# A change to a kernel

A Trainium2 kernel in raw Bass. Each change is traced through the code before it is run; then its result is given, and at the end why.

## The inputs

From the reference program:

~~~python
D_MODEL = 1024
BATCH = 1
SEQ = 512
DEPTH = 2
DEC_BATCH = 1
DEC_SEQ = 1024
PAST_LEN = 128
GRID_W = 64
BLOCK = 128
HEAD_DIM = 64
CONV_DIM = D_MODEL // 2
CONV_WIDTH = 31
WIN_HEADS = (D_MODEL // 2) // HEAD_DIM
WIN_KV_HEADS = 2
WINDOW = 128
ROT_DIM_B = HEAD_DIM // 4
ROPE_THETA_B = 500000.0
AX_HEADS = D_MODEL // HEAD_DIM
AX_KV_HEADS = 4
ROPE_THETA_C = 10000.0
N_EXPERTS = 16
D_EXPERT = D_MODEL
CAPACITY_FACTOR = 2
ALPHA = (2 * DEPTH) ** 0.25
BETA = (8 * DEPTH) ** -0.25
N_EVEN = (DEPTH + 1) // 2
N_ODD = DEPTH // 2
AB_Q = WIN_HEADS * HEAD_DIM
AB_KV = WIN_KV_HEADS * HEAD_DIM
AB_IN = 2 * CONV_DIM + AB_Q + 2 * AB_KV
C_Q = AX_HEADS * HEAD_DIM
C_KV = AX_KV_HEADS * HEAD_DIM
C_IN = C_Q + 2 * C_KV
LN_EPS = 1e-5
RMS_EPS = 1e-6
kernel_name = 'hybrid_conv_window_axial_ec_encoder'
_drawn_inputs = setup_inputs
def setup_inputs(seed: int = 0) -> dict:
    key = jax.random.key(seed)
    ks = jax.random.split(key, 24)
    nrm = jax.random.normal
    f32 = jnp.float32
    d = D_MODEL
    return {
        'x_prompt': nrm(ks[0], (BATCH, SEQ, d), f32),
        'x_sample': nrm(ks[1], (DEC_BATCH, DEC_SEQ, d), f32),
        'ab_w_in': nrm(ks[2], (N_EVEN, d, AB_IN), f32) * d ** -0.5,
        'ab_conv_w': nrm(ks[3], (N_EVEN, CONV_WIDTH, CONV_DIM), f32) * CONV_WIDTH ** -0.5,
        'ab_conv_b': nrm(ks[4], (N_EVEN, CONV_DIM), f32) * 0.02,
        'ab_conv_ln_g': 1.0 + 0.02 * nrm(ks[5], (N_EVEN, CONV_DIM), f32),
        'ab_conv_ln_b': 0.02 * nrm(ks[6], (N_EVEN, CONV_DIM), f32),
        'ab_sink': nrm(ks[7], (N_EVEN, WIN_HEADS), f32),
        'ab_w_out': nrm(ks[8], (N_EVEN, CONV_DIM + AB_Q, d), f32) * (CONV_DIM + AB_Q) ** -0.5 * BETA,
        'c_w_in': nrm(ks[9], (N_ODD, d, C_IN), f32) * d ** -0.5,
        'c_q_norm': 1.0 + 0.02 * nrm(ks[10], (N_ODD, HEAD_DIM), f32),
        'c_k_norm': 1.0 + 0.02 * nrm(ks[11], (N_ODD, HEAD_DIM), f32),
        'c_w_out': nrm(ks[12], (N_ODD, C_Q, d), f32) * C_Q ** -0.5 * BETA,
        'ln1_g': 1.0 + 0.02 * nrm(ks[13], (DEPTH, d), f32),
        'ln1_b': 0.02 * nrm(ks[14], (DEPTH, d), f32),
        'moe_router': nrm(ks[15], (DEPTH, d, N_EXPERTS), f32) * d ** -0.5,
        'moe_w_gate': nrm(ks[16], (DEPTH, N_EXPERTS, d, D_EXPERT), f32) * d ** -0.5,
        'moe_w_up': nrm(ks[17], (DEPTH, N_EXPERTS, d, D_EXPERT), f32) * d ** -0.5,
        'moe_w_down': nrm(ks[18], (DEPTH, N_EXPERTS, D_EXPERT, d), f32) * D_EXPERT ** -0.5 * BETA,
        'ln2_g': 1.0 + 0.02 * nrm(ks[19], (DEPTH, d), f32),
        'ln2_b': 0.02 * nrm(ks[20], (DEPTH, d), f32),
    }
def setup_inputs(seed=0):
    import zlib
    import numpy as np
    out = dict(_drawn_inputs(seed))
    spreads = {}
    factors = {'ab_conv_b': 8.0,
     'ab_conv_ln_g': 8.0,
     'ab_conv_ln_b': 8.0,
     'ab_sink': 45.566,
     'c_q_norm': 8.0,
     'c_k_norm': 8.0}
    for name, (base, spread) in spreads.items():
        noise = np.random.default_rng([zlib.crc32(name.encode()), seed]).standard_normal(out[name].shape)
        drawn = base * np.exp(spread * noise) if base else spread * noise
        out[name] = __import__('jax').numpy.asarray(drawn.astype(out[name].dtype))
    for name, factor in factors.items():
        out[name] = (out[name] * factor).astype(out[name].dtype)
    return out
~~~

## The kernel

This version passes the check below. Parts that the changes do not touch are left out, as marked.

~~~python
from contextlib import ExitStack, contextmanager
import numpy as np
import concourse.bass as bass
from concourse import mybir
P = 128
D = 1024
KD = D // P
SEQ = (512, 1024)
GROUP_TILES = tuple(s // P for s in SEQ)
GROUP_FIRST = (0, GROUP_TILES[0])
TILES = sum(GROUP_TILES)
TOK = TILES * P
HALF = 512
DEPTH = 2
DH = 64
CONV = 512
CT = CONV // P
TAPS = 31
WIN_H, WIN_KV = 8, 2
WIN_Q, WIN_KVD = WIN_H * DH, WIN_KV * DH
AB_IN = 2 * CONV + WIN_Q + 2 * WIN_KVD
ROT = DH // 4
AX_H, AX_KV = 16, 4
AX_Q, AX_KVD = AX_H * DH, AX_KV * DH
C_IN = AX_Q + 2 * AX_KVD
GRID_W = 64
EXPERTS = 16
CAP = tuple(2 * s // EXPERTS for s in SEQ)
SLOTS = sum(CAP)
ALPHA = (2 * DEPTH) ** 0.25
SCALE = DH ** -0.5
LN_EPS = 1e-5
RMS_EPS = 1e-6
MASKED = -1.0e30
PROMPT_ROW = 64
SEGMENT_ROW = 32
SEGMENT = tuple(n // 2 for n in SEQ)
STRIP = 32
PICK_ROWS = PROMPT_ROW + SEGMENT_ROW + EXPERTS
# ... lines 40 to 46 stand in the diff
ALU = mybir.AluOpType
ACT = mybir.ActivationFunctionType
AX = mybir.AxisListType
class Steps:
    def __init__(self, eng, sem):
        self.eng, self.sem, self.base, self.here = eng, sem, 0, 0
    def add(self, instruction):
        instruction.then_inc(self.sem, 1)
        self.here += 1
        return self.base + self.here
    def settle(self):
        self.eng.wait_ge(self.sem, self.base + self.here)
    def link(self, instruction):
        self.add(instruction)
        self.settle()
    @contextmanager
    def loop(self, turns, each):
        start = self.base + self.here
        with self.eng.Fori(0, turns) as i:
            self.base, self.here = start + i * each, 0
            yield i
            assert self.here == each, (self.here, each)
        self.base, self.here = start + turns * each, 0
class Tile:
    def __init__(self, i, n):
        self.t, self.pair, self.slot = i * 2 + n, i + n // 2, n % 2
        self.i, self.n = i, n
    def next(self, by=1):
        return Tile(self.i, self.n + by)
def tile_steps(loop, step):
    step(Tile(0, 0), True, True, False, False)
    step(Tile(0, 1), True, True, True, False)
    with loop as i:
        step(Tile(i, 2), True, True, True, True)
        step(Tile(i, 3), True, True, True, True)
    step(Tile(0, TILES - 2), True, True, True, True)
    step(Tile(0, TILES - 1), True, False, True, True)
    step(Tile(0, TILES), False, False, True, True)
    step(Tile(0, TILES + 1), False, False, False, True)
class Core:
    def __init__(self, nc):
        self.nc, self.count, self.stack, self.sems = nc, 0, None, None
    @contextmanager
    def stage(self):
        outer = self.stack, self.sems
        self.sems = []
        with ExitStack() as self.stack:
            yield
            if self.sems:
                self.nc.clear_and_free_semaphores(self.sems)
                self.nc.all_engine_barrier()
        self.stack, self.sems = outer
    def sb(self, name, shape, dt=F32):
        self.count += 1
        return self.stack.enter_context(self.nc.sbuf_tensor(f"{name}_{self.count}", shape, dt))
    def ps(self, name, cols):
        self.count += 1
        return self.stack.enter_context(self.nc.psum_tensor(f"{name}_{self.count}", [P, cols], F32))
    def sem(self, name):
        self.count += 1
        self.sems.append(self.nc.alloc_semaphore(f"{name}_{self.count}"))
        return self.sems[-1]
    def block(self):
        return self.nc.Block()
def next_address(nc):
    return -(-nc.sbuf_base // 32) * 32
def row_broadcast(vector, parts=P):
    return vector.rearrange("(o n) -> o n", o=1).to_broadcast([parts, vector.shape[0]])
def layer_norm_rows(nc, steps, row, out, stats, mv, gain, shift, var_ready, rstd_ready, tile):
    n = row.shape[1] // HALF
    for h in range(n):
        steps.add(nc.vector.bn_stats(stats[:, 6 * h:6 * h + 6], row[:, h * HALF:(h + 1) * HALF]))
    steps.settle()
    nc.vector.memset(mv[:, 2:3], 0.0)
    steps.link(nc.vector.bn_aggr(mv[:, 0:2], stats[:, 0:6 * n]))
    nc.vector.tensor_scalar(mv[:, 2:3], mv[:, 1:2], LN_EPS, None, ALU.add).then_inc(var_ready, 1)
    steps.eng.wait_ge(rstd_ready, tile + 1)
    steps.link(nc.vector.tensor_scalar(out, row, mv[:, 0:1], mv[:, 3:4], ALU.subtract, ALU.mult))
    if shift is None:
        return nc.vector.tensor_tensor(out, out, gain, ALU.mult)
# ... lines 127 to 130 left out
def tap_reach(part, step):
    g = 0 if part[0] < SEQ[0] else 1
    a, b = GROUP_FIRST[g] * P, (GROUP_FIRST[g] + GROUP_TILES[g]) * P
# ... lines 134 to 145 left out
def project_conv_window(c, m, glu, keys, values, cat, taps, conv_b, under_picks, under_cat):
# ... lines 147 to 151 left out
    with c.stage():
# ... lines 153 to 167 left out
        conv = cat[:, 0:CT, :]
        xT_ps, ug_ps, qkv_ps, q_ps, g_ps = c.ps("xT_ps", 1024), c.ps("ug_ps", 1024), c.ps("qkv_ps", 1024), c.ps("q_ps", WIN_Q), c.ps("g_ps", CONV)
        ident_in, taps_in, x_in = c.sem("ident_in"), c.sem("taps_in"), [c.sem("x_in0"), c.sem("x_in1")]
        qkv_in, ug_in = [c.sem(f"qkv_in{k}") for k in range(KD)], [c.sem(f"ug_in{k}") for k in range(KD)]
        qkv_high, qkv_low, ug_high, ug_low = (c.sem(n) for n in ("qkv_high", "qkv_low", "ug_high", "ug_low"))
        xT_done, xh_ready, xl_ready, qkv_done, copied, rotated, qkT_done, qT_ready, k_ready, q_stored = (
            c.sem(n) for n in ("xT_done", "xh_ready", "xl_ready", "qkv_done", "copied", "rotated", "qkT_done", "qT_ready", "k_ready", "q_stored"))
        ug_done, sig_ready, gl_ready, gT_done, glu_ready, dve, tapped, cleared = (
            c.sem(n) for n in ("ug_done", "sig_ready", "gl_ready", "gT_done", "glu_ready", "dve", "tapped", "cleared"))
# ... lines 177 to 180 left out
        with c.block() as block:
# ... lines 182 to 306 left out
            def _(v):
                s = Steps(v, dve)
                done = [0]
                def low_x(t):
                    v.wait_ge(xh_ready, t + 1)
                    nc.vector.tensor_tensor(xl[:, t % 2, :], xT_ps[:], xh[:, t % 2, :].bitcast(F32), ALU.subtract).then_inc(xl_ready, 1)
                def low_ug(k):
                    v.wait_ge(ug_high, k + 1)
                    nc.vector.tensor_tensor(wl[:, k, ug_cols], raw_ug[:, k % 6, :], wh[:, k, ug_cols].bitcast(F32), ALU.subtract).then_inc(ug_low, 1)
# ... lines 316 to 343 left out
                for k in range(KD):
                    v.wait_ge(qkv_high, k + 1)
                    nc.vector.tensor_tensor(wl[:, k, kv_cols], raw_qkv[:, k, :], wh[:, k, kv_cols].bitcast(F32), ALU.subtract).then_inc(qkv_low, 1)
# ... lines 347 to 363 left out
def window_and_taps(c, m, keys, values, glu, cat, taps, conv_b, early, left):
# ... lines 365 to 370 left out
    with c.stage():
# ... lines 372 to 380 left out
        conv = cat[:, 0:CT, :]
        loaded, q_in, weights_in = c.sem("loaded"), [c.sem(f"q_in{u}") for u in range(RING)], c.sem("weights_in")
        scores, masked, bias, expd, inverse, normed, pT_done, pT_act, o_done, oT_out, dve, tapped = (
            c.sem(n) for n in ("scores", "masked", "bias", "expd", "inverse", "normed", "pT_done", "pT_act", "o_done",
# ... lines 385 to 390 left out
        with c.block() as block:
# ... lines 392 to 499 left out
            def _(act):
# ... lines 501 to 517 left out
                def out(t):
                    act.wait_ge(o_done, 2 * t + 2)
                    nc.scalar.activation(cat[:, CT:2 * CT, t * P:(t + 1) * P], o_ps[:].rearrange("p (c n) -> p c n", c=CT), ACT.Copy).then_inc(oT_out, 1)
# ... lines 521 to 529 left out
def norm_channels(c, m, cat, early, wh, wl):
    nc = c.nc
    PAIRS, AHEAD = TILES // 2, 4
    with c.stage():
# ... lines 534 to 538 left out
        ident_in, par_in, const, dve = c.sem("ident_in"), c.sem("par_in"), c.sem("const"), c.sem("dve")
        turned, var_ready, rstd_ready, bias_ready, normed, returned, cat_ready = (
            c.sem(n) for n in ("turned", "var_ready", "rstd_ready", "bias_ready", "normed", "returned", "cat_ready"))
        w_high, w_low = c.sem("w_high"), c.sem("w_low")
        def as_raw(k, view):
            return view.rearrange("p (j n) -> p j n", n=early[k].shape[2])
        with c.block() as block:
# ... lines 546 to 551 left out
            def _(pool):
                pool.memset(half[:], -0.5).then_inc(const, 1)
                pool.wait_ge(const, 1)
                for t in range(TILES):
                    pool.wait_ge(var_ready, t + 1)
                    pool.tensor_tensor(mv[:, t % AHEAD, 3:4], mv[:, t % AHEAD, 2:3], half[:], ALU.pow).then_inc(rstd_ready, 1)
            @block.tensor
            def _(pe):
                def turn(t):
                    if t >= AHEAD:
                        pe.wait_ge(normed, t - AHEAD + 1)
                    for ct in range(CT):
                        last = nc.tensor.transpose(f_ps[t % AHEAD][:, ct * P:(ct + 1) * P], cat[:, ct, t * P:(t + 1) * P], ident[:])
# ... lines 565 to 582 left out
            def _(v):
                s = Steps(v, dve)
                def measure(t):
# ... lines 586 to 591 left out
                    nc.vector.tensor_scalar(of[:, 2:3], of[:, 1:2], LN_EPS, None, ALU.add).then_inc(var_ready, 1)
# ... lines 593 to 596 left out
                def low(k):
                    v.wait_ge(w_high, k + 1)
                    nc.vector.tensor_tensor(as_raw(k, wl[:, k, :]), early[k], as_raw(k, wh[:, k, :]).bitcast(F32), ALU.subtract).then_inc(w_low, 1)
                measure(0)
                measure(1)
                for t in range(TILES):
# ... lines 603 to 605 left out
                    if t >= TILES - KD:
                        low(t - (TILES - KD))
                v.wait_ge(w_low, KD)
            @block.scalar
            def _(act):
# ... lines 611 to 613 left out
                    if t >= 2:
                        act.wait_ge(returned, t - 1)
                    nc.scalar.activation(row[:, t % 2, :], f_ps[t % AHEAD][:], ACT.Identity, bias=of[:, 4:5], scale=of[:, 3:4]).then_inc(normed, 1)
                def silu(pair):
                    act.wait_ge(returned, 2 * pair + 2)
                    for ct in range(CT):
                        last = nc.scalar.activation(cat[:, ct, pair * 2 * P:(pair + 1) * 2 * P], b_ps[pair % 2][:, ct * 2 * P:(ct + 1) * 2 * P], ACT.Silu,
                                                    bias=par[:, 1, ct:ct + 1], scale=par[:, 0, ct:ct + 1])
                    last.then_inc(cat_ready, 1)
                def high(k):
                    nc.scalar.activation(as_raw(k, wh[:, k, :]), early[k], ACT.Copy).then_inc(w_high, 1)
                high(0)
                high(1)
                for t in range(TILES):
                    normalise(t)
                    if t < KD - 2:
                        high(t + 2)
                    if t == 0:
                        act.wait_ge(par_in, 32)
                    if t >= 3 and t % 2:
                        silu((t - 3) // 2)
                silu(PAIRS - 1)
                act.wait_ge(cat_ready, PAIRS)
def out_weight_rows(m, layer, k):
    w_out = m["ab_w_out"][0] if layer == 0 else m["c_w_out"][0]
    heads = [2 * k + side if layer == 0 and k < CT else k // 4 * 8 + side * 4 + k % 4 for side in range(2)]
    return [w_out[head * DH:(head + 1) * DH, :] for head in heads]
def early_weight(keys, k):
    return keys[:, 2 * k:2 * k + 2, 0:SEQ[0]]
class Picks:
    def __init__(self, c):
        self.left = c.sb("left", [PICK_ROWS, 2, SEGMENT[1]])
        self.best, self.where = c.sb("best", [PICK_ROWS, CAP[1]]), c.sb("where", [PICK_ROWS, CAP[1]], U32)
    def clear(self, nc, steps):
        steps.add(nc.vector.memset(self.best[:], 0.0))
        steps.add(nc.vector.memset(self.where[:], 0))
        steps.settle()
        return nc.vector.memset(self.left[:, 0, :], -1.0)
    def place(self, tile):
        g = 0 if tile < GROUP_FIRST[1] else 1
        part, at = divmod((tile - GROUP_FIRST[g]) * P, SEGMENT[g])
        row = (PROMPT_ROW if g == 0 else 0) + part * SEGMENT_ROW
        return self.left[row:row + EXPERTS, 0, at:at + P]
    def round(self, nc, steps, r):
        rows = slice(0, SAMPLE_ROWS if r < SAMPLE_ROUNDS else PICK_ROWS)
        now, eight = self.left[rows, r % 2, :], slice(8 * r, 8 * r + 8)
        steps.link(nc.vector.max(out=self.best[rows, eight], in_=now))
        steps.add(nc.vector.max_index(out=self.where[rows, eight], in_max=self.best[rows, eight], in_values=now))
        if r + 1 < ROUNDS:
            steps.link(nc.vector.match_replace(out=self.left[rows, (r + 1) % 2, :], in_to_replace=self.best[rows, eight], in_values=now, imm_value=-2.0))
        else:
            steps.settle()
def project_out(c, m, layer, early, x_src, cat, picks, spare, wh=None):
    nc = c.nc
    with c.stage():
        EARLY, SPLIT = len(early), wh is not None
        raw = c.sb("w_raw", [P, 2, D]) if EARLY < KD else None
        if not SPLIT:
            wh = c.sb("w_high", [P, KD, D], F32R)
        wl = spare[:, 0:KD * D].rearrange("p (k n) -> p k n", k=KD)
        wr, fold, four = c.sb("router", [P, KD, STRIP]), c.sb("fold", [P, EXPERTS]), c.sb("logits_in_four", [P, P])
        ident = c.sb("ident", [P, P])
        gain, shift = c.sb("gain", [P, D]), c.sb("shift", [P, D])
        ah, al = (spare[:, (KD + 2 * n) * D:(KD + 2 * n + 2) * D].rearrange("p (u k n) -> p u k n", u=2, k=KD) for n in range(2))
        x = c.sb("x", [P, 2, D])
        row = c.sb("row", [P, D])
        stats, mv = c.sb("stats", [P, 12]), c.sb("mv", [P, 4])
        half = c.sb("minus_half", [P, 1])
        x1, ax1 = c.sb("x1", [P, 2, D]), c.sb("ax1", [P, 2, D])
        xT = c.sb("xT", [P, D])
        late = [] if EARLY == KD else [raw[:, 0, :], raw[:, 1, :], x1[:, 0, :], x1[:, 1, :], ax1[:, 0, :], ax1[:, 1, :], row[:], xT[:]]
        def raw_weight(k):
            return early[k] if k < EARLY else late[k - EARLY]
        def as_raw(k, view):
            return view if k >= EARLY else view.rearrange("p (j n) -> p j n", n=early[k].shape[2])
        prob, pr = c.sb("prob", [P, EXPERTS]), c.sb("prob_stats", [P, 4])
        y_ps, t_ps = [c.ps("y_ps0", D), c.ps("y_ps1", D)], c.ps("t_ps", D)
        r_ps, rT_ps = c.ps("r_ps", HALF), c.ps("rT_ps", HALF)
        tables_in, w_in, a_in = c.sem("tables_in"), [c.sem(f"w_in{k}") for k in range(KD)], [c.sem("a_in0"), c.sem("a_in1")]
        w_high, w_low, a_high, a_low = c.sem("w_high"), c.sem("w_low"), c.sem("a_high"), c.sem("a_low")
# ... lines 694 to 699 stand in the diff
        def row_of(t):
            return (t + GROUP_FIRST[1]) % TILES
        def tile_rows(t):
            return slice(row_of(t) * P, (row_of(t) + 1) * P)
        def steps_of(step):
            for t in range(TILES + 2):
                step(Tile(0, t), t < TILES, t + 1 < TILES, 1 <= t <= TILES, t >= 2)
        x1_out = [c.sem("x1_out0"), c.sem("x1_out1")]
        with c.block() as block:
            @block.sync
            def _(sp):
                def load(a):
                    sp.dma_start(x[:, a.slot, :], x_src[tile_rows(a.t), :]).then_inc(a_in[a.slot], 16)
                for k in range(EARLY, KD):
                    for side, rows in enumerate(out_weight_rows(m, layer, k)):
                        sp.dma_start(raw_weight(k)[DH * side:DH * (side + 1), :], rows).then_inc(w_in[k], 16)
                load(Tile(0, 0))
                sp.dma_start(ident[:], m["ident"]).then_inc(tables_in, 16)
                sp.dma_start(gain[:], row_broadcast(m["ln1_g"][layer])).then_inc(tables_in, 16)
                sp.dma_start(shift[:], row_broadcast(m["ln1_b"][layer])).then_inc(tables_in, 16)
                sp.dma_start(wr[:, :, 0:EXPERTS], m["moe_router"][layer].rearrange("(k p) n -> p k n", p=P)).then_inc(tables_in, 16)
                for strip in range(P // STRIP):
                    sp.dma_start(fold[strip * STRIP:(strip + 1) * STRIP, :], m["ident"][0:STRIP, 0:EXPERTS]).then_inc(tables_in, 16)
                load(Tile(0, 1))
                for t in range(2, TILES):
                    sp.wait_ge(res_done, t + 1)
                    load(Tile(0, t))
            @block.gpsimd
# ... lines 728 to 743 stand in the diff
                        if arriving:
                            pe.wait_ge(w_low, k + 1)
                        for n, (one, other) in enumerate(((ah, wh), (ah, wl), (al, wh))):
                            last = nc.tensor.matmul(y_ps[at.slot][:, cols], one[:, at.slot, k, :], other[:, k, cols],
                                                    start=(k == 0 and n == 0), stop=(k == KD - 1 and n == 2))
                    if h == 1 and blocks[-1] == KD - 1:
                        last.then_inc(y_done, 1)
                def step(at, product, following, normed, routed):
                    before, old = at.next(-1), at.next(-2)
                    arriving = not normed and not SPLIT
                    if product:
                        products(at, 0, arriving, range(0, KD // 2))
                    if routed:
                        if old.t == 0:
                            pe.wait_ge(blank, 1)
                        pe.wait_ge(xT_ready, old.t + 1)
                        pe.wait_ge(prob_ready, old.t + 1)
                        for k in range(KD):
                            strip = k % (P // STRIP)
                            last = nc.tensor.matmul(four_ps[strip * STRIP:(strip + 1) * STRIP, :], wr[:, k, :], xT[:, k * P:(k + 1) * P],
                                                    start=(k < P // STRIP), stop=(k >= KD - P // STRIP))
                        last.then_inc(four_done, 1)
                    if product:
                        products(at, 0, arriving, range(KD // 2, KD))
                    if routed:
                        pe.wait_ge(four_ready, old.t + 1)
                        nc.tensor.matmul(logits, four[:], fold[:], start=True, stop=True).then_inc(r_done, 1)
                    if product:
                        products(at, 1, False, range(0, KD // 2))
                    if normed:
                        pe.wait_ge(tables_in, TABLES)
                        pe.wait_ge(x1_ready, before.t + 1)
                        for k in range(KD):
                            last = nc.tensor.transpose(t_ps[:, k * P:(k + 1) * P], x1[:, before.slot, k * P:(k + 1) * P], ident[:])
                        last.then_inc(xT_done, 1)
                    if routed:
                        pe.wait_ge(prob_ready, old.t + 2)
                        pe.wait_ge(aff_ready, old.t + 1)
                        nc.tensor.transpose(rT_ps[0:EXPERTS, 0:P], prob[:], ident[:]).then_inc(rT_done, 1)
                    if product:
                        products(at, 1, False, range(KD // 2, KD))
                steps_of(step)
            @block.vector
            def _(v):
                s = Steps(v, dve)
                done = [0]
                def rounds(count):
                    if count:
                        v.wait_ge(aff_ready, GROUP_TILES[1] + 1)
                    for _ in range(count):
                        picks.round(nc, s, done[0])
                        done[0] += 1
                def low(a):
                    v.wait_ge(a_high, a.t + 1)
                    nc.vector.tensor_tensor(al[:, a.slot, :, :], cat[:, :, tile_rows(a.t)], ah[:, a.slot, :, :].bitcast(F32), ALU.subtract).then_inc(a_low, 1)
                def step(at, product, following, normed, routed):
                    new, old = at.next(-1), at.next(-2)
                    if normed:
                        v.wait_ge(y_done, new.t + 3)
                        v.wait_ge(a_in[new.slot], new.pair * 16 + 16)
                        if new.t > 0:
                            v.wait_ge(x1_ready, new.t)
                        nc.vector.scalar_tensor_tensor(row[:], x[:, new.slot, :], ALPHA, y_ps[new.slot][:], ALU.mult, ALU.add).then_inc(res_done, 1)
                        v.wait_ge(res_done, new.t + 3)
                        v.wait_ge(x1_out[new.slot], new.pair * 32 + 32)
                        v.wait_ge(xT_done, new.t + 1)
                        v.wait_ge(ax_ready, new.t + 1)
                        for h in range(2):
                            s.add(nc.vector.bn_stats(stats[:, 6 * h:6 * h + 6], row[:, h * HALF:(h + 1) * HALF]))
                        s.settle()
                        s.link(nc.vector.bn_aggr(mv[:, 0:2], stats[:]))
                        nc.vector.tensor_scalar(mv[:, 2:3], mv[:, 1:2], LN_EPS, None, ALU.add).then_inc(var_ready, 1)
# ... lines 816 to 823 stand in the diff
                        if at.t == TILES:
                            rounds(1)
# ... lines 826 to 832 stand in the diff
                    low(Tile(0, 0))
                else:
                    for k in range(KD):
                        v.wait_ge(w_high, k + 1)
                        if k and EARLY:
                            v.wait_ge(w_low, k)
                        nc.vector.tensor_tensor(as_raw(k, wl[:, k, :]), raw_weight(k), as_raw(k, wh[:, k, :]).bitcast(F32), ALU.subtract).then_inc(w_low, 1)
                        if k == 0:
                            low(Tile(0, 0))
                s.add(nc.vector.memset(wr[:, :, EXPERTS:STRIP], 0.0))
                picks.clear(nc, s).then_inc(blank, 1)
                v.wait_ge(tables_in, TABLES)
                steps_of(step)
                assert done[0] == SOON_ROUNDS
            @block.scalar
            def _(act):
                def high(a):
                    act.wait_ge(y_done, a.t + 1)
                    nc.scalar.activation(ah[:, a.slot, :, :], cat[:, :, tile_rows(a.t)], ACT.Copy).then_inc(a_high, 1)
                def step(at, product, following, normed, routed):
                    new, old = at.next(-1), at.next(-2)
                    if following:
                        high(at.next())
                    if routed:
                        act.wait_ge(four_done, old.t + 1)
                        nc.scalar.activation(four[:], four_ps, ACT.Copy).then_inc(four_ready, 1)
                    if normed:
                        act.wait_ge(x1_ready, new.t + 1)
                        act.wait_ge(x1_out[new.slot], new.pair * 32 + 32)
                        nc.scalar.activation(ax1[:, new.slot, :], x1[:, new.slot, :], ACT.Copy, scale=ALPHA).then_inc(ax_ready, 1)
                        act.dma_start(m["x1"][tile_rows(new.t), :], x1[:, new.slot, :]).then_inc(x1_out[new.slot], 16)
                        act.wait_ge(ax_ready, new.t + 3)
                        act.dma_start(m["acc"][tile_rows(new.t), :], ax1[:, new.slot, :]).then_inc(x1_out[new.slot], 16)
                    if routed:
                        act.wait_ge(neg_ready, old.t + 1)
                        act.wait_ge(rT_done, old.t + 1)
                        nc.scalar.activation(prob[:], logits, ACT.Exp, bias=pr[:, 0:1], accum_out=pr[:, 1:2]).then_inc(exp_done, 1)
                    if normed:
                        act.wait_ge(xT_done, new.t + 3)
                        nc.scalar.activation(xT[:], t_ps[:], ACT.Copy).then_inc(xT_ready, 1)
                    if routed:
                        act.wait_ge(rT_done, old.t + 2)
                        if old.t == 0:
                            act.wait_ge(blank, 1)
                        nc.scalar.activation(picks.place(row_of(old.t)), rT_ps[0:EXPERTS, 0:P], ACT.Copy).then_inc(aff_ready, 1)
                act.sem_inc(xT_done, 2)
                act.sem_inc(y_done, 2)
                act.sem_inc(ax_ready, 2)
                act.sem_inc(aff_ready, 1)
                act.sem_inc(rT_done, 1)
                for u in range(2):
                    act.sem_inc(x1_out[u], 32)
                if SPLIT:
                    high(Tile(0, 0))
                else:
                    for k in range(KD):
                        if k >= EARLY:
                            act.wait_ge(w_in[k], 32)
                        nc.scalar.activation(as_raw(k, wh[:, k, :]), raw_weight(k), ACT.Copy).then_inc(w_high, 1)
                        if k == 0:
                            high(Tile(0, 0))
                steps_of(step)
                for u in range(2):
                    act.wait_ge(x1_out[u], 32 * (TILES // 2) + 32)
def experts(c, m, layer, selected, soon=()):
    nc = c.nc
    R = PROMPT_ROW + EXPERTS
    N = SEGMENT[1]
    BEST = CAP[1]
    SC, PC = CAP[1], CAP[0]
    CHUNKS, PIECES = 6, 12
    RAW, SPLIT = 4, 4
    GU = KD
    QUADS = KD // 2
    TURN_AFTER = (3, 4, 5, 6)
    PAIRS = EXPERTS // 2
    BLANKS = 13
    with c.stage():
        raw = c.sb("raw", [P, RAW, 4 * D])
        ident = c.sb("ident", [P, P])
# ... lines 913 to 920 left out
        high, low = c.sb("high", [P, SPLIT, 2 * D], F32R), c.sb("low", [P, SPLIT, 2 * D], F32R)
# ... lines 922 to 932 left out
        loaded, zeroed, chosen, listed = (c.sem(n) for n in ("loaded", "zeroed", "chosen", "listed"))
        w_in = [c.sem(f"w_in{n}") for n in range(RAW)]
        x_in = [c.sem("x_in0"), c.sem("x_in1")]
        gids_ready, sids_ready, high_ready, low_ready, piece_done, turned, xh_ready, xT_ready = (
            c.sem(n) for n in ("gids_ready", "sids_ready", "high_ready", "low_ready", "piece_done", "turned", "xh_ready", "xT_ready"))
        cross_ready = c.sem("cross_ready")
        summed, silu_ready, h_made, hi_ready, h_ready, yl_ready, ys_ready, yp_ready, added, dve = (
            c.sem(n) for n in ("summed", "silu_ready", "h_made", "hi_ready", "h_ready", "yl_ready", "ys_ready", "yp_ready", "added", "dve"))
        turn_done, fetched, soon_in = c.sem("turn_done"), c.sem("fetched"), c.sem("soon_in")
# ... lines 942 to 947 left out
        def piece_view(n):
            slot = raw[:, n // 2 % RAW, :]
            if n % PIECES < GU:
                at = n % 2 * P
                return slot.rearrange("p (n k f) -> p n k f", n=2, k=KD)[:, :, :, at:at + P]
            return slot.rearrange("p (n k f) -> p n k f", n=2, k=2)[:, n % 2, :, :]
        def split_view(part, n):
            slot = part[:, n % SPLIT, :]
            if n % PIECES < GU:
                return slot.rearrange("p (n k f) -> p n k f", n=2, k=KD)
            return slot.rearrange("p (k f) -> p k f", k=2)
# ... lines 959 to 964 left out
        def pairs_of(eng, pair):
            with eng.Fori(0, PAIRS - 1) as i:
                pair(i, False)
            pair(PAIRS - 1, True)
        with c.block() as block:
            @block.sync
            def _(sp):
# ... lines 972 to 974 left out
                with sp.Fori(0, PAIRS) as i:
# ... lines 976 to 1045 left out
            def _(pe):
# ... lines 1047 to 1063 left out
                def pair(i, at_last):
                    for u in range(2):
                        e = i * 2 + u
                        pe.wait_ge(xT_ready, e * QUADS + QUADS)
                        for f in range(GU):
                            pe.wait_ge(low_ready, e * PIECES + f + 1 + 2 * RAW)
                            pe.wait_ge(summed, e * KD + f + 1)
                            wh, wl = split_view(high, f), split_view(low, f)
# ... lines 1072 to 1087 left out
                        for n in range(GU, PIECES):
                            pe.wait_ge(low_ready, e * PIECES + n + 1 + 2 * RAW)
                            wh, wl = split_view(high, n), split_view(low, n)
# ... lines 1091 to 1164 left out
            def _(v):
# ... lines 1166 to 1172 left out
                def split(e, u, n):
                    v.wait_ge(high_ready, e * PIECES + n + 1)
                    at = u * PIECES + n
                    nc.vector.tensor_tensor(split_view(low, at), piece_view(at), split_view(high, at).bitcast(F32), ALU.subtract).then_inc(low_ready, 1)
                def turn(u, first, q, at_first=False):
                    v.wait_ge(xh_ready, first + q + 1)
                    nc.vector.tensor_tensor(xT[:, u, 2 * q:2 * q + 2, 1, :], turned_view(q, at_first),
                                            xT[:, u, 2 * q:2 * q + 2, 0, :].bitcast(F32), ALU.subtract).then_inc(xT_ready, 1)
                def rest_of_h(e, n):
                    v.wait_ge(hi_ready, e * KD + n + 1)
                    hf = h[:, n % 2, :]
                    nc.vector.tensor_tensor(hT[:, n, SLOTS:SLOTS + PC], hf[:, SC:SLOTS], hT[:, n, SC:SLOTS].bitcast(F32), ALU.subtract)
                    nc.vector.tensor_tensor(hT[:, n, SLOTS + PC:2 * SLOTS], hf[:, 0:SC], hT[:, n, 0:SC].bitcast(F32), ALU.subtract).then_inc(h_ready, 1)
# ... lines 1186 to 1188 left out
                for r in range(SOON_ROUNDS, ROUNDS):
# ... lines 1190 to 1198 left out
                s.add(nc.vector.tensor_tensor(wheref[0:R, :], wheref[0:R, :], otherf, ALU.subtract))
# ... lines 1200 to 1244 left out
def project_axial(c, m, keys, values, under_keys, under_picks, soon):
# ... lines 1246 to 1252 left out
    with c.stage():
# ... lines 1254 to 1275 left out
        tables_in, norms_in, ident_in = c.sem("tables_in"), c.sem("norms_in"), c.sem("ident_in")
        w_in, r_in, rope_in = [c.sem(f"w_in{k}") for k in range(KD)], [c.sem("r_in0"), c.sem("r_in1")], [c.sem("rope_in0"), c.sem("rope_in1")]
        x2_out, q_out = c.sem("x2_out"), c.sem("q_out")
        w_high, w_low = c.sem("w_high"), c.sem("w_low")
        const, dve, var_ready, rstd_ready, x2_ready, xT_done, xh_ready, xl_ready, chunk_done, copied, squared, ms_ready, rms_ready = (
            c.sem(n) for n in ("const", "dve", "var_ready", "rstd_ready", "x2_ready", "xT_done", "xh_ready", "xl_ready", "chunk_done",
                               "copied", "squared", "ms_ready", "rms_ready"))
        rotated, high_ready, parts_ready, qkT_done, qT_ready = (
            c.sem(n) for n in ("rotated", "high_ready", "parts_ready", "qkT_done", "qT_ready"))
# ... lines 1285 to 1288 left out
        with c.block() as block:
# ... lines 1290 to 1327 left out
            def _(pool):
                pool.memset(half[:], -0.5).then_inc(const, 1)
                pool.wait_ge(const, 1)
                def layer_norm_root(t):
                    pool.wait_ge(var_ready, t + 1)
# ... lines 1333 to 1456 left out
            def _(v):
                s = Steps(v, dve)
                def stats_of(t):
# ... lines 1460 to 1465 left out
                    nc.vector.tensor_scalar(mean[:, 2:3], mean[:, 1:2], LN_EPS, None, ALU.add).then_inc(var_ready, 1)
                def apply(t):
                    row, mean = r[:, t % 2, :], mv[:, t % 2, :]
                    s.link(nc.vector.scalar_tensor_tensor(row, row, mean[:, 0:1], gain[:], ALU.subtract, ALU.mult))
                    v.wait_ge(rstd_ready, t + 1)
                    nc.vector.scalar_tensor_tensor(row, row, mean[:, 3:4], shift[:], ALU.mult, ALU.add).then_inc(x2_ready, 1)
                def low_x(t):
                    v.wait_ge(xh_ready, t + 1)
                    nc.vector.tensor_tensor(xl[:, t % 2, :], xT_ps[:], xh[:, t % 2, :].bitcast(F32), ALU.subtract).then_inc(xl_ready, 1)
# ... lines 1475 to 1497 left out
                def low(t):
                    v.wait_ge(high_ready, t + 1)
                    nc.vector.tensor_tensor(by_head[:, :, 1, :], heads(t), by_head[:, :, 0, :].bitcast(F32), ALU.subtract).then_inc(parts_ready, 1)
                def low_w(k):
                    v.wait_ge(w_high, k + 1)
                    nc.vector.tensor_tensor(wl[:, k, :], raw[k][:], wh[:, k, :].bitcast(F32), ALU.subtract).then_inc(w_low, 1)
# ... lines 1504 to 1521 left out
                for t in range(TILES + 1):
# ... lines 1523 to 1532 left out
                    if t:
                        low(t - 1)
def axial_attention(c, m, keys, values, cat, early):
# ... lines 1536 to 1540 left out
    with c.stage():
# ... lines 1542 to 1547 left out
        loaded, q_in = c.sem("loaded"), [c.sem("q_in0"), c.sem("q_in1")]
        weights_in = c.sem("weights_in")
        low_up, low_down, keys_ready, spread_in = c.sem("low_up"), c.sem("low_down"), c.sem("keys_ready"), c.sem("spread_in")
# ... lines 1551 to 1553 left out
        scores, top_ready, expd, inverse, p_ready, pT_done, pT_ready, pv_done, o_out = (
            c.sem(n) for n in ("scores", "top_ready", "expd", "inverse", "p_ready", "pT_done", "pT_ready", "pv_done", "o_out"))
        def schedule(eng, g, run):
            first, tiles = GROUP_FIRST[g], GROUP_TILES[g]
            run(first, 0, 0, False)
            run(first, 1, 1, False)
            with eng.Fori(0, tiles - 2) as i:
# ... lines 1561 to 1568 left out
        with c.block() as block:
            @block.sync
            def _(sp):
# ... lines 1572 to 1579 left out
                with sp.Fori(1, GROUP_TILES[0]) as t:
# ... lines 1581 to 1583 left out
                with sp.Fori(GROUP_TILES[0], GROUP_TILES[0] + 2) as t:
                    load(t)
                sp.wait_ge(scores, number(GROUP_TILES[0], 0, 2 * SET))
# ... lines 1587 to 1589 left out
                with sp.Fori(GROUP_TILES[0] + 2, TILES) as t:
# ... lines 1591 to 1593 left out
            def _(pe):
# ... lines 1595 to 1598 left out
                for g in range(len(SEQ)):
# ... lines 1600 to 1641 left out
                    pe.wait_ge(pT_ready, number(first + GROUP_TILES[g], 0, 1))
                    for k in range(nk // P):
                        pv(first + GROUP_TILES[g] - 1, 1, k)
# ... lines 1645 to 1679 left out
            def _(act):
# ... lines 1681 to 1685 left out
                for g in range(len(SEQ)):
# ... lines 1687 to 1695 left out
                    def out(tile, side):
                        act.wait_ge(pv_done, tile * 2 + side + 3)
                        nc.scalar.activation(cat[:, SHARE * side:SHARE * (side + 1), bass.ds(tile * P, P)],
# ... lines 1699 to 1706 left out
                    for side in range(2):
                        out(first + GROUP_TILES[g] - 1, side)
def final_norm(c, m):
    nc = c.nc
    with c.stage():
# ... lines 1712 to 1715 left out
        r_in = [c.sem(f"r_in{t}") for t in range(TILES)]
        affine_in, const, total_ready, mean_ready, squares_ready, var_ready, rstd_ready, centred, y_ready, y_out = (
            c.sem(n) for n in ("affine_in", "const", "total_ready", "mean_ready", "squares_ready", "var_ready", "rstd_ready",
                               "centred", "y_ready", "y_out"))
        with c.block() as block:
# ... lines 1721 to 1743 left out
            def _(pool):
                pool.memset(half[:], -0.5).then_inc(const, 1)
                pool.wait_ge(const, 1)
                for t in range(TILES):
                    one = slice(t, t + 1)
                    pool.wait_ge(var_ready, t + 1)
                    pool.tensor_tensor(rstd[:, one], var[:, one], half[:], ALU.pow).then_inc(rstd_ready, 1)
            @block.vector
            def _(v):
                def variance(t):
                    one = slice(t, t + 1)
                    v.wait_ge(squares_ready, t + 1)
                    nc.vector.tensor_scalar(var[:, one], squares[:, one], 1.0 / D, LN_EPS, ALU.mult, ALU.add).then_inc(var_ready, 1)
# ... lines 1757 to 1769 left out
def trunk(nc, m):
# ... lines 1771 to 1775 left out
    with c.stage():
        under_picks = next_address(nc)
        picks = Picks(c)
        with c.stage():
            under_cat = next_address(nc)
            cat = c.sb("cat", [P, KD, TOK])
            with c.stage():
# ... lines 1783 to 1785 left out
                left = project_conv_window(c, m, glu, keys, values, cat, taps, conv_b, under_picks, under_cat)
# ... lines 1787 to 1789 left out
                window_and_taps(c, m, keys, values, glu, cat, taps, conv_b, early, left)
            spare, wh = c.sb("spare", [P, (KD + 4) * D], F32R), c.sb("w_high", [P, KD, D], F32R)
            wl = spare[:, 0:KD * D].rearrange("p (k n) -> p k n", k=KD)
            norm_channels(c, m, cat, early, wh, wl)
            project_out(c, m, 0, early, m["x"], cat, picks, spare[:], wh)
# ... lines 1795 to 1799 left out
        with c.stage():
# ... lines 1801 to 1804 left out
            cat = c.sb("cat", [P, KD, TOK])
            early = [early_weight(under_keys, k) for k in range(3)]
            axial_attention(c, m, keys, values, cat, early)
            project_out(c, m, 1, early, m["x2"], cat, picks, keys[:].rearrange("p k n -> p (k n)"))
# ... lines 1809 to 1848 left out
~~~

## The check

Each version is built for the chip and then run in the instruction-level simulator with its race detector on. The run must end, and the outputs must be finite and agree with the reference within bounds. A version can fail by a data race, a semaphore race, a deadlock, NaN or inf, wrong values, a read of memory that it has not written, or a refusal by the build. The simulator fills memory that was never written with NaN and refuses most reads of bytes that still belong to an earlier tile. The race detector takes semaphore waits and drains, with what follows from them, as order. Queue order serves between TensorE's matmuls and transposes, except in the row-tile case below; on another engine it does not order a compute instruction's write after an earlier compute instruction's read, whatever the distance. It also counts as data races, when nothing orders them, two engines on one PSUM bank and 32-partition quadrant, reads included; two matmuls from different row tiles of one tiling mode into one bank and quadrant; and two Pool instructions in which different Q7 cores both read or both write the same 16 partitions, the cores being counted from each operand's start partition. A wait on an engine's compute instruction covers its earlier compute instructions. Most reads of SBUF or PSUM bytes last written under another tensor's name are refused, padding included.

## Change 1, to the kernel above

~~~diff
--- before.py
+++ after.py
@@ -40,7 +40,7 @@
 SAMPLE_ROWS = SEGMENT_ROW + EXPERTS
 ROUNDS = CAP[1] // 8
 SAMPLE_ROUNDS = ROUNDS - CAP[0] // 8
-SOON_ROUNDS = SAMPLE_ROUNDS - 1
+SOON_ROUNDS = SAMPLE_ROUNDS
 F32 = mybir.dt.float32
 F32R = mybir.dt.float32r
 U32 = mybir.dt.uint32
@@ -694,6 +694,7 @@
         y_done, res_done, var_ready, rstd_ready, x1_ready, ax_ready, xT_done, xT_ready, r_done, neg_ready, exp_done, prob_ready, rT_done, aff_ready, dve, const = (
             c.sem(n) for n in ("y_done", "res_done", "var_ready", "rstd_ready", "x1_ready", "ax_ready", "xT_done", "xT_ready", "r_done",
                                "neg_ready", "exp_done", "prob_ready", "rT_done", "aff_ready", "dve", "const"))
+        a_low_next = c.sem("a_low_next")
         blank, four_done, four_ready = c.sem("blank"), c.sem("four_done"), c.sem("four_ready")
         TABLES = 16 * (4 + P // STRIP)
         four_ps, logits = r_ps[:, 0:P], r_ps[:, 2 * P:2 * P + EXPERTS]
@@ -728,16 +729,22 @@
             def _(pool):
                 pool.memset(half[:], -0.5).then_inc(const, 1)
                 pool.wait_ge(const, 1)
-                with pool.Fori(0, TILES // 2) as i:
-                    for u in range(2):
-                        t = i * 2 + u
-                        pool.wait_ge(var_ready, t + 1)
+                for t in range(TILES + 1):
+                    if t:
+                        pool.wait_ge(var_ready, t)
                         pool.tensor_tensor(mv[:, 3:4], mv[:, 2:3], half[:], ALU.pow).then_inc(rstd_ready, 1)
+                    if t + 1 < TILES:
+                        a = Tile(0, t + 1)
+                        pool.wait_ge(a_high, a.t + 1)
+                        pool.tensor_tensor(al[:, a.slot, :, :], cat[:, :, tile_rows(a.t)], ah[:, a.slot, :, :].bitcast(F32), ALU.subtract).then_inc(a_low_next, 1)
             @block.tensor
             def _(pe):
                 def products(at, h, arriving, blocks=range(KD)):
                     if h == 0 and blocks[0] == 0:
-                        pe.wait_ge(a_low, at.t + 1)
+                        if at.t == 0:
+                            pe.wait_ge(a_low, 1)
+                        else:
+                            pe.wait_ge(a_low_next, at.t)
                         pe.wait_ge(res_done, at.t + 1)
                     cols = slice(h * HALF, (h + 1) * HALF)
                     for k in blocks:
@@ -816,8 +823,6 @@
                         s.link(nc.vector.scalar_tensor_tensor(row[:], row[:], mv[:, 0:1], gain[:], ALU.subtract, ALU.mult))
                         v.wait_ge(rstd_ready, new.t + 1)
                         nc.vector.scalar_tensor_tensor(x1[:, new.slot, :], row[:], mv[:, 3:4], shift[:], ALU.mult, ALU.add).then_inc(x1_ready, 1)
-                    if following:
-                        low(at.next())
                     if routed:
                         v.wait_ge(r_done, old.t + 1)
                         nc.vector.tensor_reduce(pr[:, 0:1], logits, AX.X, ALU.max, negate=True).then_inc(neg_ready, 1)
@@ -826,7 +831,7 @@
                         v.wait_ge(exp_done, old.t + 1)
                         s.link(nc.vector.reciprocal(pr[:, 2:3], pr[:, 1:2]))
                         nc.vector.tensor_scalar(prob[:], prob[:], pr[:, 2:3], None, ALU.mult).then_inc(prob_ready, 1)
-                    rounds({GROUP_TILES[1] + 1: 1, GROUP_TILES[1] + 2: 2, GROUP_TILES[1] + 3: 2, TILES: 1}.get(at.t, 0))
+                    rounds({GROUP_TILES[1] + 1: 1, GROUP_TILES[1] + 2: 3, GROUP_TILES[1] + 3: 2, TILES: 1}.get(at.t, 0))
                 v.sem_inc(res_done, 2)
                 v.sem_inc(prob_ready, 1)
                 if SPLIT:
~~~

### Trace

1. Hunks in order.
   - `SOON_ROUNDS = SAMPLE_ROUNDS`: 7 becomes 8 (ROUNDS = 128/8 = 16, SAMPLE_ROUNDS = 16 - 64/8 = 8).
   - New semaphore `a_low_next`.
   - Pool block: the `Fori` becomes a Python loop t = 0..12 holding the pow for tile t-1 and an `al` subtraction for tile t+1, touching `mv`, `al`, `cat`, `ah`.
   - TensorE: tile 0 waits `a_low` 1, tile n waits `a_low_next` n.
   - VectorE: `low(at.next())` is removed.
   - `rounds` at step 10: 2 becomes 3.

2. Round count. Keys 9, 10, 11, 12 give 1+3+2+1 = 7, and `if at.t == TILES: rounds(1)` adds 1. The total is 8, so `assert done[0] == SOON_ROUNDS` holds.
   - Every round r = 0..7 has r < SAMPLE_ROUNDS, hence rows 0:48.
   - With `row_of(t) = (t+4) % 12`, tiles 0..7 are the sample tiles. `v.wait_ge(aff_ready, 9)`, with one initial increment, means all eight have been placed.
   - Prompt tiles are written meanwhile into rows 64:80 and 96:112, which are disjoint from 0:48.
   - Round 7 writes `left[0:48, 0, :]`. Round 8, in the experts stage, reads slot 0 over all rows, where the prompt values were placed. The parity fits.
   - Round 7 ends on `steps.link`, so max_index and match_replace are both waited for.
   - The experts loop now starts at r = 8. Lines 1190 to 1198 of its body are left out and nothing is claimed about them.

3. Counts of `a_low_next`. Pool at t = 0 treats tile 1 and makes it 1; at t = 5, tile 6 makes it 6; at t = 10, tile 11 makes it 11. At t = 11 and 12 `t + 1 < TILES` is false. TensorE waits `a_low_next >= at.t`, so tile n needs exactly the n-th increment. Only Pool increments it and only tile 0 uses `a_low`, which is incremented once.

4. Is the `al` slot free when Pool writes it? For tile 6, slot 0, Pool waits `a_high` 7. ScalarE's `high(6)` followed `act.wait_ge(y_done, 7)`; with two initial increments that is the completion of tile 4's products, the last reader of slot 0 of both `ah` and `al`. The chain TensorE, ScalarE, Pool orders the write. For tile 2 it is `y_done` 3, tile 0 complete; tile 0's `al` came from VectorE's `low`, which TensorE waited for. Tile 1 uses a fresh slot.

5. May ScalarE overwrite `ah` while Pool still reads it? `high(8)` waits for tile 6's products, which TensorE began after `a_low_next` 6, the Pool instruction that read `ah` slot 0. This closes by semaphores and not by queue order.

6. Does Pool's new place produce a cycle? Pool at t = 0 needs `a_high` 2; ScalarE step 0 issues `high(1)` on `y_done` 2, present from the start. At t = 1 the pow needs `var_ready` 1. That needs tile 0's products, then VectorE step 1 past `xT_done` 1 and `ax_ready` 1, both covered by initial increments. Then `a_high` 3 needs `y_done` 3, the same tile 0.
   - Middle, t = 6: the pow is for tile 5, then the subtraction for tile 7, whose `high(7)` needs tile 5 complete. TensorE step 6 uses tile 6, prepared at t = 5, so it does not depend on Pool t = 6.
   - ScalarE in step 6 issues `high(7)` before it waits for `x1_ready` 6, and that value comes from the pow that Pool does before `wait_ge(a_high, 8)`.
   - At t = 12 only the pow for tile 11 remains.
   No cycle appears.

7. Pow hazards. The write of `mv[:, 3:4]` for tile n follows `var_ready` n+1, before which VectorE waited `x1_ready` n, its read of the previous value. Both Pool instructions span 128 partitions from partition 0, so a Q7 core meets only its own partitions. `pool.wait_ge(const, 1)` covers `half`.

8. Operand legality. The operands are `cat`, `ah` and `al`, all SBUF, shape [128, 8, 128], with the same views as VectorE's `low`. The Trainium skill's GPSIMD page bars only PSUM for such elementwise work, and none is involved. The subtraction is the same fp32 one, stored into the same F32R view.

9. What goes with the removed VectorE block is `wait_ge(a_high, ...)`. It also covered earlier ScalarE instructions. VectorE's remaining needs have their own waits: `ax_ready` before x1 is rewritten, `exp_done` before `prob` is scaled, and `aff_ready` before the rounds. The earlier `exp_done` also covers the bias read of `pr[:, 0:1]`.

10. TensorE's old `a_low` wait also covered VectorE work. Are there orphans?
    - `y_ps` reuse: `res_done` at.t+1, tile at-2.
    - `wr` padding: `blank`.
    - x1 transposes: `x1_ready`.
    - Writes of `four_ps` and `logits`, which share one `r_ps` bank: `prob_ready` old+1 covers the previous tile's VectorE reduction and, through `exp_done`, ScalarE's read. The wait on `four_ready` precedes the logits matmul.
    - `wl` in layer 1: the `w_low` waits in step 0 of TensorE.
    All are closed.

11. Earlier timing of tile 1. Previously VectorE wrote `al` slot 1 after all its `wl` work; Pool may now write while VectorE still reads `early` weights. In layer 1 `al` slot 1 is columns 11264 to 12287 of the flattened `keys`. The making of `under_keys` is left out. If it matches `keys` with 1536 columns per row, `early` for k = 0..2 ends at row 5, column 512, that is 8192, below `al`. The wait `if k and EARLY` fits that layout. In layer 0 `spare` is a tensor of its own and `wl` is finished earlier.

12. Weighing. No printed line gives a fault. The riskiest new access is Pool's write of `al[:, a.slot]` against TensorE's reads two tiles back, closed by `act.wait_ge(y_done, a.t + 1)` before `a_high`. Residual doubt lies in the left-out experts rounds and the placement of `under_keys`. The forecast is that it passes.

Verdict before the run: it passes the check (chance of passing: 85 in 100).

### Result

The version passed the check. It also gave the right result on a Trainium2 chip.

## Why change 1 passed

A near version failed with a semaphore race:

~~~text
SemaphoreRace: PE (I-4998) waits for semaphore $114 a_low_154 >= 1, which can be met by DVE (I-5903) (incremented it to 1) and also by Pool (I-4950) (incremented it to 2): on hardware the wait may pass after either.
~~~

From that version to this one:

~~~diff
--- before.py
+++ after.py
@@ -695,4 +695,5 @@
             c.sem(n) for n in ("y_done", "res_done", "var_ready", "rstd_ready", "x1_ready", "ax_ready", "xT_done", "xT_ready", "r_done",
                                "neg_ready", "exp_done", "prob_ready", "rT_done", "aff_ready", "dve", "const"))
+        a_low_next = c.sem("a_low_next")
         blank, four_done, four_ready = c.sem("blank"), c.sem("four_done"), c.sem("four_ready")
         TABLES = 16 * (4 + P // STRIP)
@@ -736,10 +737,13 @@
                         a = Tile(0, t + 1)
                         pool.wait_ge(a_high, a.t + 1)
-                        pool.tensor_tensor(al[:, a.slot, :, :], cat[:, :, tile_rows(a.t)], ah[:, a.slot, :, :].bitcast(F32), ALU.subtract).then_inc(a_low, 1)
+                        pool.tensor_tensor(al[:, a.slot, :, :], cat[:, :, tile_rows(a.t)], ah[:, a.slot, :, :].bitcast(F32), ALU.subtract).then_inc(a_low_next, 1)
             @block.tensor
             def _(pe):
                 def products(at, h, arriving, blocks=range(KD)):
                     if h == 0 and blocks[0] == 0:
-                        pe.wait_ge(a_low, at.t + 1)
+                        if at.t == 0:
+                            pe.wait_ge(a_low, 1)
+                        else:
+                            pe.wait_ge(a_low_next, at.t)
                         pe.wait_ge(res_done, at.t + 1)
                     cols = slice(h * HALF, (h + 1) * HALF)
~~~

The easiest place to break was the hand-over of `al` to TensorE, because two engines now fill it. VectorE's `low(Tile(0, 0))` makes tile 0 and increments `a_low`; Pool makes tiles 1 to 11 and increments `a_low_next`. TensorE waits `a_low` 1 for tile 0 and `pe.wait_ge(a_low_next, at.t)` for the others. Each semaphore has one incrementing engine, so each value means one known tile.

In the near version Pool's line ended in `.then_inc(a_low, 1)`. Nothing orders VectorE's tile 0 against Pool's tile 1, which waits only for `a_high` 2. The message says that `a_low` >= 1 can be met by DVE or by Pool, so TensorE could start tile 0 with slot 0 of `al` unwritten. The rule comes from the message. In the kernel before the change VectorE made every increment of `a_low`, which protected the same wait.

Slot reuse holds through `act.wait_ge(y_done, a.t + 1)`: for tile 6, `y_done` 7 is two initial increments plus tiles 0 to 4. The reader of the slot, tile 4, has then finished before `a_high` 7 releases Pool. The rounds total 1+3+2+1+1 = 8, which meets the assert.

The trace in hindsight. One sentence of step 6 is false: TensorE step 6 does depend on Pool t = 6, since `pe.wait_ge(x1_ready, before.t + 1)` waits for tile 5's x1, which needs the pow that Pool does at t = 6. It needs only that pow, which comes before `wait_ge(a_high, 8)` and itself needs nothing of TensorE later than tile 5's products, so the finding of no cycle stands. Step 3 decided it: eleven increments of `a_low_next`, tile n waiting for the n-th, and `a_low` incremented once, which is exactly the point on which the near version failed. Steps 4 to 6 close slot reuse and the possible cycle, and their values hold on recount.

Step 2 left the body of the experts rounds open, and step 11 rested on an assumed 1536-column match of `under_keys` with `keys`, since those lines are left out. The pass settles both doubts for the check, and the chip run gave the right result.

To carry over. When part of one engine's work moves to another engine, check whether both now increment one semaphore with nothing ordering the increments; if so, a wait below the combined total that can be met by one engine's increments and also by the other's does not say whose tile is ready.
